# A change to a kernel

A Trainium2 kernel in raw Bass. Each change is traced through the code before it is run; then its result is given, and at the end why.

## The inputs

From the reference program:

~~~python
D_MODEL = 1024
BATCH = 1
SEQ = 512
DEPTH = 1
MIX_WIDTH = D_MODEL
N_MIXERS = 4
GROUP_WIDTH = MIX_WIDTH // N_MIXERS
HEADS_PER_GROUP = 4
HEAD_DIM = GROUP_WIDTH // HEADS_PER_GROUP
CONV_WIDTH = 31
MOBA_BLOCK = 256
MOBA_TOPK = 3
Q_CHUNK = 128
N_BUCKETS = 32
T5_MAX_DISTANCE = 128
POOL_WINDOWS = (2, 4, 8, 16)
N_POOL_GROUPS = len(POOL_WINDOWS)
POOL_GROUP_WIDTH = GROUP_WIDTH // N_POOL_GROUPS
SGU_CHUNK = 128
N_EXPERTS = 32
TOP_K = 4
D_FF = D_MODEL
SWIGLU_LIMIT = 7.0
SWIGLU_ALPHA = 1.702
EXPERT_BLOCK = 128
EPS = 1e-6
CONV_IN = 2 * GROUP_WIDTH
ATTN_IN = 3 * GROUP_WIDTH
POOL_IN = GROUP_WIDTH
SGU_IN = 2 * GROUP_WIDTH
CONV_OFF = 0
ATTN_OFF = CONV_OFF + CONV_IN
POOL_OFF = ATTN_OFF + ATTN_IN
SGU_OFF = POOL_OFF + POOL_IN
IN_WIDTH = SGU_OFF + SGU_IN
kernel_name = "hybrid_conv_moba_pool_sgu_moe"
_drawn_inputs = setup_inputs
def setup_inputs(seed: int = 0) -> dict:
    key = jax.random.key(seed)
    ks = jax.random.split(key, 28)
    f32 = jnp.float32
    def nrm(k, shape, scale):
        return jax.random.normal(k, shape, f32) * scale
    L, D, GW, H = DEPTH, D_MODEL, GROUP_WIDTH, HEADS_PER_GROUP
    return {
        'x': nrm(ks[0], (BATCH, SEQ, D), 1.0),
        'c': nrm(ks[1], (BATCH, D), 1.0),
        'w_mod': nrm(ks[2], (L, D, 6 * D), 0.5 * D ** -0.5),
        'b_mod': nrm(ks[3], (L, 6 * D), 0.02),
        'norm1_g': 1.0 + nrm(ks[4], (L, D), 0.05),
        'w_in': nrm(ks[5], (L, D, IN_WIDTH), D ** -0.5),
        'conv_w': nrm(ks[6], (L, CONV_WIDTH, GW), CONV_WIDTH ** -0.5),
        'conv_b': nrm(ks[7], (L, GW), 0.02),
        'conv_norm_g': 1.0 + nrm(ks[8], (L, GW), 0.05),
        'conv_norm_b': nrm(ks[9], (L, GW), 0.02),
        'rel_bias': nrm(ks[10], (N_BUCKETS, H), 0.3),
        'pool_w': nrm(ks[11], (L, N_POOL_GROUPS, POOL_GROUP_WIDTH, POOL_GROUP_WIDTH), POOL_GROUP_WIDTH ** -0.5),
        'pool_scale': 1.0 + nrm(ks[12], (L, GW), 0.05),
        'sgu_norm_g': 1.0 + nrm(ks[13], (L, GW), 0.05),
        'sgu_norm_b': nrm(ks[14], (L, GW), 0.02),
        'sgu_w': nrm(ks[15], (L, H, SGU_CHUNK, SGU_CHUNK), SGU_CHUNK ** -0.5),
        'sgu_b': 1.0 + nrm(ks[16], (L, H, SGU_CHUNK), 0.05),
        'mix_out_g': 1.0 + nrm(ks[17], (L, MIX_WIDTH), 0.05),
        'w_out': nrm(ks[18], (L, MIX_WIDTH, D), MIX_WIDTH ** -0.5),
        'norm2_g': 1.0 + nrm(ks[19], (L, D), 0.05),
        'router_w': nrm(ks[20], (L, D, N_EXPERTS), D ** -0.5),
        'router_b': nrm(ks[21], (L, N_EXPERTS), 0.01),
        'exp_w1': nrm(ks[22], (L, N_EXPERTS, D, 2 * D_FF), D ** -0.5),
        'exp_b1': nrm(ks[23], (L, N_EXPERTS, 2 * D_FF), 0.02),
        'exp_w2': nrm(ks[24], (L, N_EXPERTS, D_FF, D), D_FF ** -0.5),
        'exp_b2': nrm(ks[25], (L, N_EXPERTS, D), 0.02),
        'final_norm_g': 1.0 + nrm(ks[26], (D,), 0.05),
    }
def setup_inputs(seed=0):
    import zlib
    import numpy as np
    out = dict(_drawn_inputs(seed))
    spreads = {}
    factors = {'norm1_g': 2.842,
     'conv_b': 5.931,
     'conv_norm_g': 12.008,
     'conv_norm_b': 27.186,
     'pool_scale': 15.239,
     'sgu_norm_g': 31.628,
     'sgu_norm_b': 64.0,
     'sgu_b': 23.323,
     'mix_out_g': 3.122,
     'router_b': 22.847,
     'exp_b1': 8.0,
     'exp_b2': 23.769,
     'norm2_g': 2.673}
    for name, (base, spread) in spreads.items():
        noise = np.random.default_rng([zlib.crc32(name.encode()), seed]).standard_normal(out[name].shape)
        drawn = base * np.exp(spread * noise) if base else spread * noise
        out[name] = jnp.asarray(drawn.astype(out[name].dtype))
    for name, factor in factors.items():
        out[name] = (out[name] * factor).astype(out[name].dtype)
    return out
~~~

## The kernel

This version passes the check below. Parts that the changes do not touch are left out, as marked.

~~~python
import math
from contextlib import ExitStack
import numpy as np
import concourse.bass as bass
from concourse import mybir
ALU = mybir.AluOpType
# ... lines 7 to 12 stand in the diff
D, S = 1024, 512
NT = S // P
KC = D // P
GW, NH, HD = 256, 4, 64
TAPS = 31
PADT = TAPS - 1
NE, TOPK, DFF = 32, 4, 1024
LIM, ALPHA, EPS = 7.0, 1.702, 1e-6
MAXBLK = NE + S * TOPK // P
# ... lines 22 to 67 left out
def build(nc, a, consts_d, buckets_d, out_d):
    with ExitStack() as ctx:
        def sb(name, shape, dt=F32):
# ... lines 71 to 81 stand in the diff
        sguw_r = colsT[:, 5, :].rearrange("p (h j) -> p h j", h=NH)
        pc = sb("pc", [P, R_N + 2 * TAPS])
        taps = pc[:, R_N:R_N + 2 * TAPS]
        cond = sb("cond", [P, KC])
        mod = sb("mod", [P, 48])
        gs1 = sb("gs1", [P, KC])
        gs2 = sb("gs2", [P, KC])
        st = sb("st", [P, 160])
# ... lines 90 to 94 left out
        def view(kb, n):
            return arena[:, kb * 256:kb * 256 + n]
# ... lines 97 to 106 left out
        poolw = view(55, 2 * P).rearrange("p (c d) -> p c d", c=2)
        gate2 = view(56, D)
        bias_row = view(40, NDIST)[0:NH, :]
# ... lines 110 to 134 stand in the diff
        i8 = routing[:, 672:704].bitcast(U32).rearrange("p (t k) -> p t k", t=NT)
        i8f = routing[:, 704:736].rearrange("p (t k) -> p t k", t=NT)
        gk = routing[:, 736:752].rearrange("p (t k) -> p t k", t=NT)
        gsum = routing[:, 752:756]
        cnt = routing[:, 768:800]
# ... lines 140 to 150 stand in the diff
        cur_out = sb("cur_out", [P, 1], U32)
        cur_tok = sb("cur_tok", [P, 1], U32)
        cmp_be = view(0, MAXBLK * NE).rearrange("p (b e) -> p b e", b=MAXBLK)
        ps = ctx.enter_context(nc.psum_tensor("ps", [P, 8, 512], F32))
# ... lines 155 to 160 stand in the diff
        eps = cst[:, C_EPS:C_EPS + 1]
        def col(r):
            return pc[:, r:r + 1]
        l_cst, l_par, l_x, l_row, l_sgu = (sem("l_" + n) for n in ("cst", "par", "x", "row", "sgu"))
        l_w1 = [sem(f"l_w1_{k}") for k in range(KC)]
        l_w2 = [sem(f"l_w2_{c}") for c in range(4)]
        l_bt, l_x1, l_be, l_pw = (sem("l_" + n) for n in ("bt", "x1", "be", "pw"))
        l_fin = [sem(f"l_fin_{t}") for t in range(NT)]
        st_bias, st_h2, st_out = (sem("st_" + n) for n in ("bias", "h2", "out"))
        names = """e_act e_glu m_modA t_par c_par c_cond v_ss a_ss v_var a_sd v_xn t_bias c_bias v_mod0 m_mod0 c_mod t_hT a_hT
# ... lines 171 to 184 stand in the diff
        wout_r = a["w_out"].rearrange("l (c j p) n -> (l c) p j n", p=P, j=2)
        w1_r = a["exp_w1"].rearrange("l e (k p) n -> (l e) k p n", p=P)
        w2_r = a["exp_w2"].rearrange("l e (c p j) n -> (l e) c p (j n)", p=P, j=2)
        ys_r = ys_d.rearrange("(t p k) d -> t p (k d)", p=P, k=TOPK)
        out_r = out_d.rearrange("b (t p) d -> (b t) p d", p=P)
        N_PAR = 12
        def part(t):
            return slice(P * t, P * (t + 1))
# ... lines 193 to 199 left out
        def settle(eng):
            eng.wait_ge(s["v_tables"], 1)
        block = ctx.enter_context(nc.Block())
        @block.sync
        def _(sp):
# ... lines 205 to 222 left out
            for i in range(2 * KC):
# ... lines 224 to 228 left out
                else:
                    sp.dma_start(dst[:, 0, :], wmod_r[i - KC][:, 2, :]).then_inc(l_w2[i % 4], 16)
                    sp.dma_start(dst[:, 1, :], wmod_r[i - KC][:, 5, :]).then_inc(l_w2[i % 4], 16)
            for c in range(4):
                sp.wait_ge(s["g_added"], 2 * KC - 3 + c)
                sp.dma_start(w2_slots[:, c, :].rearrange("p (j n) -> p j n", j=2), wout_r[c]).then_inc(l_w2[c], 16)
            for k in range(KC):
                sp.wait_ge(s["p_proj"], NPROJ)
                sp.dma_start(w1_slots[:, k, :], w1_r[0, k]).then_inc(l_w1[k], 16)
# ... lines 238 to 257 stand in the diff
                    sp.dma_start(w2_slots[:, c, :], w2_r[e, c]).then_inc(l_w2[c], 16)
            ge0 = sp.value_load(bendi[0:1, 0:1], min_val=0, max_val=MAXBLK - 1)
            load_w1(1, ge0)
            with sp.Fori(2, NE) as e:
                ge_w1 = sp.value_load(bendi[0:1, bass.ds(e - 1, 1)], min_val=0, max_val=MAXBLK - 1)
                load_w1(e, ge_w1)
                ge_w2 = sp.value_load(bendi[0:1, bass.ds(e - 2, 1)], min_val=0, max_val=MAXBLK - 1)
                load_w2(e - 1, ge_w2)
# ... lines 266 to 280 stand in the diff
            for i, name in enumerate(("conv_norm_g", "conv_norm_b", "pool_scale", "sgu_norm_g", "sgu_norm_b")):
                pool.dma_start(lrows[:, i, :], a[name].to_broadcast([P, GW])).then_inc(l_row, 16)
            pool.dma_start(rb_sb[:], a["router_b"].to_broadcast([P, NE])).then_inc(l_row, 16)
# ... lines 284 to 299 left out
            for i in range(2 * KC):
# ... lines 301 to 303 left out
                if i % KC == 0:
                    nc.gpsimd.tensor_copy(acc12, w2_slots[:, i % 4, :]).then_inc(s["g_added"], 1)
                else:
                    pool.wait_ge(s["g_added"], i)
                    nc.gpsimd.tensor_tensor(acc12, acc12, w2_slots[:, i % 4, :], ALU.add).then_inc(s["g_added"], 1)
            pool.wait_ge(s["v_attO"], NA)
            pool.wait_ge(s["v_sguE"], 8)
# ... lines 311 to 316 stand in the diff
            pool.wait_ge(l_be, 96)
            nc.gpsimd.tensor_copy(b_bf, b_f32[0:96, :]).then_inc(s["g_bf"], 1)
            pool.wait_ge(s["g_bf"], 1)
            nc.gpsimd.tensor_tensor(b_f32[0:96, :], b_f32[0:96, :], b_bf, ALU.subtract).then_inc(s["g_bf"], 1)
            pool.wait_ge(s["g_bf"], 2)
            nc.gpsimd.tensor_copy(b_bf[32:64, :], b_f32[32:64, :]).then_inc(s["g_bf"], 1)
            nc.gpsimd.tensor_copy(b_bf[64:96, :], b_f32[64:96, :]).then_inc(s["g_bf"], 1)
            pool.wait_ge(s["g_bf"], 4)
            nc.gpsimd.tensor_tensor(b_f32[64:96, :], b_f32[64:96, :], b_bf[64:96, :], ALU.subtract).then_inc(s["g_bf"], 1)
            pool.wait_ge(s["g_bf"], 5)
            nc.gpsimd.tensor_copy(b_bf[64:96, :], b_f32[64:96, :]).then_inc(s["g_bf"], 1)
            def gather(g):
                pool.wait_ge(b_idx, g + 1)
                nc.gpsimd.tensor_copy(cur_tok[:], idx_tok[:, bass.ds(g, 1)]).then_inc(b_cur, 1)
                pool.wait_ge(b_cur, g + 1)
                pool.sem_inc(b_issued, 1)
                pool.indirect_dma_start(xg, None, h2_d, bass.IndirectOffsetOnAxis(ap=cur_tok[:], axis=0)).then_inc(b_gat, 16)
            def scatter(g):
                pool.wait_ge(b_yev, g + 2)
                nc.gpsimd.tensor_copy(cur_out[:], idx_out[:, bass.ds(g, 1)]).then_inc(b_curs, 1)
                pool.wait_ge(b_curs, g + 1)
                pool.sem_inc(b_issued, 1)
# ... lines 339 to 357 stand in the diff
            act.wait_ge(l_cst, 16)
            act.wait_ge(s["c_par"], 1)
            nc.scalar.activation(cond[:], pc[:, R_C:R_C + KC], ACT.Silu).then_inc(s["c_cond"], 1)
            act.wait_ge(l_x, 16)
            for t in range(NT):
                nc.scalar.activation(rows[:, t, :], x_sb[:, t, :], ACT.Square, accum_out=st[:, t:t + 1]).then_inc(s["a_ss"], 1)
            sq = [0]
# ... lines 365 to 373 left out
            for k in range(KC):
                act.wait_ge(s["t_hT"], k + 1)
                nc.scalar.activation(colsT[:, k, :], ps[:, k % 2, :], ACT.Identity, bias=mod[:, k:k + 1],
                                     scale=gs1[:, k:k + 1]).then_inc(s["a_hT"], 1)
            for i, (kind, n, _) in enumerate(PROJ):
# ... lines 379 to 390 left out
                if i >= 2:
                    c = i - 2
                    act.wait_ge(l_w2[c % 4], 16 * (c // 4 + 1) if c < KC else 32 * (c // 4))
                    nc.scalar.activation(w2_slots[:, c % 4, :], w2_slots[:, c % 4, :], ACT.Copy,
                                         scale=cond[:, c % KC:c % KC + 1]).then_inc(s["a_scaled"], 1)
# ... lines 396 to 399 left out
            def att_exp(i):
# ... lines 401 to 403 left out
                nc.scalar.activation(prob[:, i % 2, 0:n], prob[:, i % 2, 0:n], ACT.Exp, bias=st[:, 64 + i:65 + i],
                                     accum_out=st[:, 80 + i:81 + i]).then_inc(s["a_att"], 1)
# ... lines 406 to 420 left out
            for t in range(NT):
                for m in range(4):
                    nc.scalar.activation(sq_dump, rows[:, t, GW * m:GW * m + GW], ACT.Square,
                                         accum_out=st[:, 96 + 4 * t + m:97 + 4 * t + m]).then_inc(s["a_ss"], 1)
                    act.wait_ge(s["a_ss"], NT + 4 * t + m + 1)
            own_root(st[:, 112:128], st[:, 96:112], GW, NT + 16)
            for k in range(KC):
                act.wait_ge(s["t_mixT"], k + 1)
                nc.scalar.activation(colsT[:, k, :], ps[:, k % 2, :], ACT.Copy, scale=col(R_MIX + k)).then_inc(s["a_mixT"], 1)
            for t in range(NT):
                act.wait_ge(s["v_x1"], t + 1)
                nc.scalar.activation(rows[:, t, :], x1[:, t, :], ACT.Square, accum_out=st[:, 128 + t:129 + t]).then_inc(s["a_ss"], 1)
# ... lines 433 to 483 stand in the diff
        def _(dve):
            V = nc.vector
            chain = [0]
            def link(ins):
                chain[0] += 1
                ins.then_inc(s["v_chain"], 1)
                dve.wait_ge(s["v_chain"], chain[0])
# ... lines 491 to 535 left out
                V.tensor_copy(dst[q, 0:lag], src[q, 0:lag]).then_inc(s["v_chain"], 1)
# ... lines 537 to 625 left out
            for t in range(NT):
                r = rows[:, t, :].rearrange("p (m c) -> p m c", m=4)
                V.tensor_tensor(r, r, st[:, 112 + 4 * t:116 + 4 * t, None].to_broadcast([P, 4, GW]), ALU.mult).then_inc(s["v_mixed"], 1)
            for t in range(NT):
# ... lines 630 to 633 left out
                link(V.tensor_tensor(gated, po, gate1, ALU.mult))
                V.tensor_tensor(x1[:, t, :], x1[:, t, :], gated, ALU.add).then_inc(s["v_x1"], 1)
# ... lines 636 to 643 stand in the diff
            for t in range(NT):
                link(V.max(v8[:, t, :], lg[:, t, :]))
                link(V.max_index(i8[:, t, :], v8[:, t, :], lg[:, t, :]))
            link(V.tensor_copy(i8f, i8))
            V.tensor_tensor(gk, v8[:, :, 0:TOPK], v8[:, :, 0:1].to_broadcast([P, NT, TOPK]), ALU.subtract).then_inc(s["v_gexp"], 1)
# ... lines 649 to 674 left out
            for b in range(1, S // P):
                link(V.scalar_tensor_tensor(nblk, cnt, float(P * b), nblk, ALU.is_gt, ALU.add))
# ... lines 677 to 682 stand in the diff
                                 bstart[:, None, :].to_broadcast([P, NT, NE]), ALU.add))
            link(V.tensor_tensor(pos, pos, memb, ALU.mult))
            dve.wait_ge(s["g_bf"], 6)
# ... lines 686 to 692 left out
            last_b = dve.value_load(bendi[0:1, NE:NE + 1], min_val=0, max_val=MAXBLK - 2)
            def one_hot(g):
                e = dve.value_load(egi[0:1, bass.ds(g, 1)], min_val=0, max_val=NE - 1)
                dve.wait_ge(b_tab, g)
                for t in range(NT):
                    last = V.tensor_scalar(hot[:, t, :], slot_no, pos[:, t, bass.ds(e, 1)], None, ALU.is_equal)
                last.then_inc(b_hot, 1)
                dve.wait_ge(b_hot, g + 1)
                V.tensor_scalar(slot_no, slot_no, float(P), None, ALU.add).then_inc(b_chain, 1)
                dve.wait_ge(b_chain, g + 1)
            def table(g):
                dve.wait_ge(b_tab, g + 1)
                V.tensor_scalar(idx_out[:, bass.ds(g, 1)], ps[:, 6, 0:1], float(EMPTY), None, ALU.add)
                V.tensor_copy(idx_tok[:, bass.ds(g, 1)], ps[:, 6, 1:2])
                V.tensor_copy(gcol[:, bass.ds(g, 1)], ps[:, 6, 2:3]).then_inc(b_idx, 1)
# ... lines 708 to 761 stand in the diff
            def turn(bank, k, src, ev, done):
                for t in range(NT):
# ... lines 764 to 767 left out
            T.transpose(ps[:, 0, 0:R_N], parms[0:R_N, :], ident[0:R_N, 0:R_N]).then_inc(s["t_par"], 1)
            T.transpose(ps[:, 0, R_N:R_N + 2 * TAPS], taps_r, ident[0:2 * TAPS, 0:2 * TAPS]).then_inc(s["t_par"], 1)
# ... lines 770 to 880 left out
            last.then_inc(s["m_mod"], 1)
            pe.wait_ge(s["v_mixed"], NT)
            for k in range(KC):
                if k >= 2:
# ... lines 885 to 890 stand in the diff
                pe.wait_ge(l_w2[c], 112)
            for t in range(NT):
# ... lines 893 to 915 left out
            for t in range(NT):
                for j in range(t + 1):
                    T.matmul(ps[:, 3, NE * t:NE * t + NE], strict if j == t else ones, memb[:, j, :],
                             start=(j == 0), stop=(j == t))
# ... lines 920 to 999 stand in the diff
        "exp_w1", "exp_b1", "exp_w2", "exp_b2", "final_norm_g"]
# ... lines 1001 to 1017 left out
~~~

## The check

Each version is built for the chip and then run in the instruction-level simulator with its race detector on. The run must end, and the outputs must be finite and agree with the reference within bounds. A version can fail by a data race, a semaphore race, a deadlock, NaN or inf, wrong values, a read of memory that it has not written, or a refusal by the build. The simulator fills memory that was never written with NaN and refuses most reads of bytes that still belong to an earlier tile.

## Change 1, to the kernel above

~~~diff
--- before.py
+++ after.py
@@ -7,6 +7,7 @@
 ACT = mybir.ActivationFunctionType
 AX = mybir.AxisListType
 F32 = mybir.dt.float32
+F32R = mybir.dt.float32r
 BF16 = mybir.dt.bfloat16
 U32 = mybir.dt.uint32
 P = 128
@@ -71,11 +72,13 @@
             return ctx.enter_context(nc.sbuf_tensor(name, shape, dt))
         def sem(name):
             return ctx.enter_context(nc.semaphore(name))
-        w1_slots = sb("w1_slots", [P, KC, 2 * DFF])
-        w2_slots = sb("w2_slots", [P, 4, 2048])
+        hl_at = (nc.sbuf_base + 31) // 32 * 32
         rows = sb("rows", [P, NT, D])
         colsT = sb("colsT", [P, KC, S])
         arena = sb("arena", [P, 16384])
+        arena_at = hl_at + 32 * 1024
+        w1_slots = sb("w1_slots", [P, KC, 2 * DFF])
+        w2_slots = sb("w2_slots", [P, 4, 2048])
         cst = sb("cst", [P, C_N])
         parms, taps_r, sgub_r = colsT[:, 0, 0:P], colsT[0:2 * TAPS, 1, 0:P], colsT[0:NH, 2, 0:P]
         buckets = colsT[0:NBUCK + 1, 3:5, :].rearrange("p a s -> p (a s)")[:, 0:NDIST]
@@ -110,25 +113,32 @@
         dense = pT[:, 2:4, :].rearrange("p c s -> p (c s)")
         sqv = pT[:, 0:2, :].rearrange("p c s -> p (c s)")
         b_f32 = view(0, 3072)
-        b_bf = view(12, 1536).bitcast(BF16)[0:96, :]
+        gate2 = view(12, D)
         x1 = view(18, NT * D).rearrange("p (t c) -> p t c", t=NT)
-        gated = view(38, D)
-        sq_dump = view(42, GW)
-        g2row = view(46, D)
+        g2row = view(34, D)
+        gated = view(46, D)
         gate1 = view(50, D)
-        a_g, a_s, a_l = (view(4 * i, DFF) for i in range(3))
-        aT = view(34, D).rearrange("p (c s) -> p c s", c=KC)
-        xT = view(38, D).rearrange("p (c s) -> p c s", c=KC)
-        xg = view(42, D)
-        y_sb = view(46, D)
-        hot = view(50, NT * P).rearrange("p (t s) -> p t s", t=NT)
-        selA = view(52, P // 2).bitcast(BF16)
-        selB = arena[:, 52 * 256 + P // 2:52 * 256 + P].bitcast(BF16)
-        routing = view(60, 1024)
-        fin_g = rows[:, 0, :]
+        sq_dump = view(54, GW)
+        b_bf = view(57, 1536).bitcast(BF16)[0:96, :]
+        HI, LO = 0, 1
+        NRING = 3
+        w_ring = nc.alloc_sbuf_tensor_at("w_ring", [P, NRING, 2, 2048], F32R, offset=hl_at)
+        a_g, a_s, a_l = (view(16 + 4 * i, DFF) for i in range(3))
+        aT = nc.alloc_sbuf_tensor_at("aT", [P, 2, KC, P], F32R, offset=arena_at + 28 * 1024)
+        xT = nc.alloc_sbuf_tensor_at("xT", [P, 2, KC, P], F32R, offset=arena_at + 36 * 1024)
+        xg = view(44, D)
+        y_sb = view(48, D)
+        hot = view(52, NT * P).rearrange("p (t s) -> p t s", t=NT)
+        selA = view(54, P // 2).bitcast(BF16)
+        selB = arena[:, 54 * 256 + P // 2:54 * 256 + P].bitcast(BF16)
+        fin_x1 = w2_slots[:, :, 0:D]
+        fin_gate2 = w2_slots[:, 0, D:2 * D]
+        fin_g = w2_slots[:, 1, D:2 * D]
+        fin_sq = w2_slots[:, 2, D:2 * D]
+        routing = view(50, 1024)
         lg = routing[:, 0:NT * NE].rearrange("p (t e) -> p t e", t=NT)
         memb = routing[:, 128:256].rearrange("p (t e) -> p t e", t=NT)
-        pos = routing[:, 256:384].rearrange("p (t e) -> p t e", t=NT)
+        pos = view(63, 128).rearrange("p (t e) -> p t e", t=NT)
         eqk = routing[:, 384:512].rearrange("p (t e) -> p t e", t=NT)
         tmpk = routing[:, 512:640].rearrange("p (t e) -> p t e", t=NT)
         v8 = routing[:, 640:672].rearrange("p (t k) -> p t k", t=NT)
@@ -140,11 +150,11 @@
         nblk = routing[:, 800:832]
         bend = routing[:, 832:864]
         bstart = routing[:, 864:896]
-        slot_no = routing[:, 896:1024]
-        vtab = view(53, NT * NE * 4).rearrange("p (t e c) -> p t e c", t=NT, c=4)
+        slot_no = arena[:, 63 * 256 + 128:64 * 256]
+        vtab = view(55, NT * NE * 4).rearrange("p (t e c) -> p t e c", t=NT, c=4)
         egf = sb("egf", [P, MAXBLK])
         egi = sb("egi", [P, MAXBLK], U32)
-        bendi = sb("bendi", [P, NE + 1], U32)
+        bendi = sb("bendi", [P, NE + 2], U32)
         idx_out = sb("idx_out", [P, MAXBLK], U32)
         idx_tok = sb("idx_tok", [P, MAXBLK], U32)
         gcol = sb("gcol", [P, MAXBLK])
@@ -155,6 +165,8 @@
         bias_d = nc.dram_tensor("bias_scratch", [NH, NDIST], F32).ap()
         skew_d = nc.dram_tensor("skew_scratch", [NH, P, NDIST], F32).ap()
         h2_d = nc.dram_tensor("h2_scratch", [S, D], F32).ap()
+        x1_d = nc.dram_tensor("x1_scratch", [S, D], F32).ap()
+        g2_d = nc.dram_tensor("gate2_scratch", [1, D], F32).ap()
         ys_d = nc.dram_tensor("ys_scratch", [S * TOPK, D], F32).ap()
         ident = cst[:, C_ID:C_ID + P]
         ones = cst[:, C_ONES:C_ONES + P]
@@ -171,14 +183,16 @@
                    p_proj e_proj w1_free a_scaled g_added g_acc m_mod c_mod12 t_wmix c_wmix g_pw v_conv t_conv
                    v_convE v_poolT m_pool v_sgu m_sgu v_sguE s_att v_att a_att t_att a_attT o_att v_attO
                    v_cx a_silu v_mixed t_mixT a_mixT m_out v_x1 v_h2 t_h2T a_h2T m_lg v_gexp a_gexp v_memb m_rank
-                   v_tables g_bf v_chain v_conv_in""".split()
+                   v_tables g_bf v_chain t_rows2 credit""".split()
         s = {n: sem(n) for n in names}
-        (b_hot, b_tab, b_idx, b_gat, b_xps, b_xT, b_min, b_sig, b_hread, b_act, b_aps, b_aT, b_yev, b_sca,
+        h_w1, h_w2, d_w1, d_w2, p_w1, p_w2 = (sem(n) for n in ("h_w1", "h_w2", "d_w1", "d_w2", "p_w1", "p_w2"))
+        q_w1, q_w2 = sem("q_w1"), sem("q_w2")
+        st_x1, st_g2 = sem("st_x1"), sem("st_g2")
+        (b_hot, b_tab, b_idx, b_gat, b_xps, b_xH, b_xL, b_min, b_sig, b_hread, b_act, b_aps, b_aH, b_aL, b_yev, b_sca,
          b_selA, b_selB, b_chain, b_cur, b_curs, b_lin, b_issued) = (sem("b_" + n) for n in (
-             "hot", "tab", "idx", "gat", "xps", "xT", "min", "sig", "hread", "act", "aps", "aT", "yev",
+             "hot", "tab", "idx", "gat", "xps", "xH", "xL", "min", "sig", "hread", "act", "aps", "aH", "aL", "yev",
              "sca", "selA", "selB", "chain", "cur", "curs", "lin", "issued"))
-        w1_used, w2_used = sem("w1_used"), sem("w2_used")
-        f_sum, f_sq, f_sd, f_o = sem("f_sum"), sem("f_sq"), sem("f_sd"), sem("f_o")
+        f_ld, f_sum, f_sq, f_sd, f_o = (sem("f_" + n) for n in ("ld", "sum", "sq", "sd", "o"))
         x_rows = a["x"].rearrange("b (t p) d -> p (b t) d", p=P)
         wmod_r = a["w_mod"].rearrange("l (k p) (g n) -> (l k) p g n", p=P, g=6)
         win_r = a["w_in"].rearrange("l (k p) n -> (l k) p n", p=P)
@@ -238,20 +252,27 @@
             for t in range(NT):
                 sp.wait_ge(s["v_h2"], t + 1)
                 sp.dma_start(h2_d[part(t), :], rows[:, t, :]).then_inc(st_h2, 16)
+            for t in range(NT):
+                sp.dma_start(x1_d[part(t), :], x1[:, t, :]).then_inc(st_x1, 16)
+            sp.dma_start(g2_d, gate2[0:1, :]).then_inc(st_g2, 16)
             for c in range(4):
                 sp.wait_ge(s["m_out"], 2 * NT)
                 sp.dma_start(w2_slots[:, c, :], w2_r[0, c]).then_inc(l_w2[c], 16)
             sp.wait_ge(s["v_tables"], 1)
             def load_w1(e, ge):
                 for k in range(KC):
-                    sp.wait_ge(w1_used, ge * KC + (k + 1))
+                    sp.wait_ge(d_w1, ge * KC + (k + 1))
+                    settle(sp)
+                    sp.wait_ge(p_w1, ge * KC + (k + 1))
                     settle(sp)
                     sp.wait_ge(l_w1[k], 16 * (e + 2))
                     settle(sp)
                     sp.dma_start(w1_slots[:, k, :], w1_r[e, k]).then_inc(l_w1[k], 16)
             def load_w2(e, ge):
                 for c in range(4):
-                    sp.wait_ge(w2_used, ge * 4 + (c + 1))
+                    sp.wait_ge(d_w2, ge * 4 + (c + 1))
+                    settle(sp)
+                    sp.wait_ge(p_w2, ge * 4 + (c + 1))
                     settle(sp)
                     sp.wait_ge(l_w2[c], 16 * (e + 7))
                     settle(sp)
@@ -266,15 +287,25 @@
             ge_l = sp.value_load(bendi[0:1, NE - 2:NE - 1], min_val=0, max_val=MAXBLK - 1)
             load_w2(NE - 1, ge_l)
             last = sp.value_load(bendi[0:1, NE:NE + 1], min_val=0, max_val=MAXBLK - 2)
+            sp.wait_ge(d_w2, last * 4 + 8)
+            sp.wait_ge(p_w2, last * 4 + 8)
+            for c in range(4):
+                sp.wait_ge(l_w2[c], 16 * (NE + 7))
+            sp.wait_ge(st_x1, 16 * NT)
+            sp.wait_ge(st_g2, 16)
+            sp.dma_start(fin_x1, x1_d.rearrange("(t p) d -> p t d", p=P)).then_inc(f_ld, 16)
+            sp.dma_start(fin_gate2, g2_d.to_broadcast([P, D])).then_inc(f_ld, 16)
+            sp.dma_start(fin_g, a["final_norm_g"].rearrange("(l d) -> l d", l=1).to_broadcast([P, D])).then_inc(f_ld, 16)
             sp.wait_ge(b_sca, last * 16 + 16)
-            sp.wait_ge(w1_used, last * KC + 2 * KC)
+            sp.wait_ge(d_w1, last * KC + 2 * KC)
+            sp.wait_ge(p_w1, last * KC + 2 * KC)
             for k in range(KC):
                 sp.wait_ge(l_w1[k], 16 * (NE + 2))
             for t in range(NT):
                 sp.dma_start(w1_slots[:, 2 * t:2 * t + 2, :], ys_r[t].rearrange("p (a b) -> p a b", a=2)).then_inc(l_fin[t], 16)
             for t in range(NT):
                 sp.wait_ge(f_o, t + 1)
-                sp.dma_start(out_r[t], x1[:, t, :]).then_inc(st_out, 16)
+                sp.dma_start(out_r[t], fin_x1[:, t, :]).then_inc(st_out, 16)
             sp.wait_ge(st_out, 16 * NT)
         @block.gpsimd
         def _(pool):
@@ -311,6 +342,7 @@
             pool.dma_start(x1, x_rows).then_inc(l_x1, 16)
             pool.dma_start(gate1, a["b_mod"][:, 2 * D:3 * D].to_broadcast([P, D])).then_inc(l_x1, 16)
             pool.dma_start(g2row, a["b_mod"][:, 5 * D:6 * D].to_broadcast([P, D])).then_inc(l_x1, 16)
+            pool.wait_ge(s["m_mod"], 1)
             for j in range(3):
                 pool.dma_start(b_f32[32 * j:32 * j + 32, 0:2048], a["exp_b1"][0]).then_inc(l_be, 16)
                 pool.dma_start(b_f32[32 * j:32 * j + 32, 2048:3072], a["exp_b2"][0]).then_inc(l_be, 16)
@@ -339,19 +371,44 @@
                 pool.indirect_dma_start(ys_d, bass.IndirectOffsetOnAxis(ap=cur_out[:], axis=0), y_sb, None,
                                         bounds_check=S * TOPK - 1, oob_is_err=False).then_inc(b_sca, 16)
             pool.wait_ge(st_h2, 16 * NT)
-            pool.wait_ge(s["t_h2T"], KC)
-            pool.dma_start(fin_g, a["final_norm_g"].rearrange("(l d) -> l d", l=1).to_broadcast([P, D])).then_inc(l_x1, 16)
             pool.wait_ge(s["v_tables"], 1)
             last_b = pool.value_load(bendi[0:1, NE:NE + 1], min_val=0, max_val=MAXBLK - 2)
+            prev_b = pool.value_load(bendi[0:1, NE + 1:NE + 2], min_val=0, max_val=MAXBLK - 3)
+            Q = slice(1536, 2048)
+            def low_w1(g, k, off=0):
+                pool.wait_ge(h_w1, g * KC + (k + 1))
+                r = (k + off) % NRING
+                nc.gpsimd.tensor_tensor(w_ring[:, r, LO, Q], w1_slots[:, k, Q], w_ring[:, r, HI, Q].bitcast(F32),
+                                        ALU.subtract).then_inc(p_w1, 1)
+            def low_w2(g, c):
+                pool.wait_ge(h_w2, g * 4 + (c + 1))
+                r = (KC + c) % NRING
+                nc.gpsimd.tensor_tensor(w_ring[:, r, LO, Q], w2_slots[:, c, Q], w_ring[:, r, HI, Q].bitcast(F32),
+                                        ALU.subtract).then_inc(p_w2, 1)
+            def step(g, sca=True, w2=True, off=0):
+                for k in range(KC):
+                    low_w1(g, k, off)
+                    if k == 3 and sca:
+                        scatter(g - 2)
+                    if k == 5:
+                        gather(g + 1)
+                if w2:
+                    for c in range(4):
+                        low_w2(g - 1, c)
+                if sca:
+                    pool.wait_ge(b_sca, g * 16 - 16)
+                pool.wait_ge(b_gat, g * 16 + 32)
             gather(0)
+            pool.wait_ge(b_gat, 16)
             pool.wait_ge(b_xps, 1)
-            gather(1)
-            with pool.Fori(1, last_b + 1) as g:
-                pool.wait_ge(b_xps, g + 1)
-                pool.wait_ge(b_gat, g * 16 + 16)
-                gather(g + 1)
-                scatter(g - 1)
-                pool.wait_ge(b_sca, g * 16)
+            step(0, sca=False, w2=False, off=1)
+            step(1, sca=False)
+            with pool.Fori(2, last_b + 1) as g:
+                step(g)
+            scatter(prev_b)
+            for c in range(4):
+                low_w2(last_b, c)
+            pool.wait_ge(b_sca, last_b * 16)
             scatter(last_b)
         @block.scalar
         def _(act):
@@ -433,51 +490,88 @@
             own_root(st[:, 132:136], st[:, 128:132], D, 2 * NT + 16)
             for k in range(KC):
                 act.wait_ge(s["t_h2T"], k + 1)
-                nc.scalar.activation(colsT[:, k, :], ps[:, k % 2, :], ACT.Identity, bias=mod[:, 24 + k:25 + k],
-                                     scale=gs2[:, k:k + 1]).then_inc(s["a_h2T"], 1)
+                nc.scalar.activation(colsT[:, k, :], ps[:, k % 2, :], ACT.Copy).then_inc(s["a_h2T"], 1)
             act.wait_ge(s["v_gexp"], 1)
             nc.scalar.activation(gk[:], gk[:], ACT.Exp).then_inc(s["a_gexp"], 1)
             act.wait_ge(s["v_tables"], 1)
             last_b = act.value_load(bendi[0:1, NE:NE + 1], min_val=0, max_val=MAXBLK - 2)
-            def evac_xT(g):
+            prev_b = act.value_load(bendi[0:1, NE + 1:NE + 2], min_val=0, max_val=MAXBLK - 3)
+            def high_x(g):
                 act.wait_ge(b_xps, g + 1)
-                for k in range(KC):
-                    last = nc.scalar.activation(xT[:, k, :], ps[:, 6 + k // 4, P * (k % 4):P * (k % 4) + P], ACT.Identity,
-                                                bias=mod[:, 24 + k:25 + k], scale=gs2[:, k:k + 1])
-                last.then_inc(b_xT, 1)
-            def evac_aT(g):
-                act.wait_ge(b_aps, g + 1)
                 for j in range(2):
-                    last = nc.scalar.activation(aT[:, 4 * j:4 * j + 4, :], ps[:, 6 + j, :].rearrange("p (c q) -> p c q", c=4), ACT.Copy)
-                last.then_inc(b_aT, 1)
+                    last = nc.scalar.activation(xT[:, HI, 4 * j:4 * j + 4, :],
+                                                ps[:, 6 + j, :].rearrange("p (c q) -> p c q", c=4), ACT.Copy)
+                last.then_inc(b_xH, 1)
+            def high_a(n):
+                act.wait_ge(b_aps, n)
+                for j in range(2):
+                    last = nc.scalar.activation(aT[:, HI, 4 * j:4 * j + 4, :],
+                                                ps[:, 6 + j, :].rearrange("p (c q) -> p c q", c=4), ACT.Copy)
+                last.then_inc(b_aH, 1)
             def sigmoid(g):
                 for j in range(2):
                     act.wait_ge(b_min, g * 2 + (j + 1))
                     sl = slice(512 * j, 512 * j + 512)
                     nc.scalar.activation(a_s[:, sl], a_g[:, sl], ACT.Sigmoid, scale=ALPHA).then_inc(b_sig, 1)
-            def evac_y(g, wait_scatter):
-                act.wait_ge(w2_used, g * 4 + 8)
+            def evac_y(n, idx, wait_scatter=True):
+                act.wait_ge(q_w2, n * 4)
                 if wait_scatter:
-                    act.wait_ge(b_sca, g * 16)
+                    act.wait_ge(b_sca, idx * 16)
                 nc.scalar.activation(y_sb.rearrange("p (j n) -> p j n", j=2), ps[:, 4:6, :], ACT.Copy,
-                                     scale=gcol[:, bass.ds(g, 1)]).then_inc(b_yev, 1)
-            evac_xT(0)
-            sigmoid(0)
-            evac_xT(1)
-            evac_aT(0)
-            sigmoid(1)
-            evac_xT(2)
-            evac_y(0, False)
+                                     scale=gcol[:, bass.ds(idx, 1)]).then_inc(b_yev, 1)
+            def high_w1(g, k, e, off=0):
+                act.wait_ge(l_w1[k], e * 16 + 48)
+                nc.scalar.activation(w_ring[:, (k + off) % NRING, HI, :], w1_slots[:, k, :], ACT.Copy).then_inc(h_w1, 1)
+            def high_w2(g, c, e):
+                act.wait_ge(l_w2[c], e * 16 + 128)
+                nc.scalar.activation(w_ring[:, (KC + c) % NRING, HI, :], w2_slots[:, c, :], ACT.Copy).then_inc(h_w2, 1)
+            def expert(g):
+                return act.value_load(egi[0:1, bass.ds(g, 1)], min_val=0, max_val=NE - 1)
+            def step(g, last_y=True, tail=True, off=0):
+                e = expert(g)
+                if tail:
+                    e_before = expert(g - 1)
+                for k in range(KC):
+                    if k >= 3:
+                        act.wait_ge(q_w1, g * KC + (k - 2))
+                    elif last_y:
+                        act.wait_ge(q_w2, g * 4 + (k - 6))
+                    elif tail:
+                        act.wait_ge(q_w1, 6 + k)
+                    high_w1(g, k, e, off)
+                    if k == 2 and last_y:
+                        evac_y(g - 1, g - 2, wait_scatter=not (isinstance(g, int) and g <= 2))
+                    if k == 7 and tail:
+                        high_a(g)
+                if tail:
+                    for c in range(4):
+                        if c < 3:
+                            act.wait_ge(q_w1, g * KC + (6 + c))
+                        else:
+                            act.wait_ge(q_w2, g * 4 - 3)
+                        high_w2(g - 1, c, e_before)
+                high_x(g + 1)
+                sigmoid(g)
+            act.wait_ge(st_h2, 16 * NT)
+            act.wait_ge(st_g2, 16)
+            high_x(0)
+            step(0, last_y=False, tail=False, off=1)
+            step(1, last_y=False)
             with act.Fori(2, last_b + 1) as g:
-                evac_aT(g - 1)
-                sigmoid(g)
-                evac_xT(g + 1)
-                evac_y(g - 1, True)
-            evac_aT(last_b)
-            evac_y(last_b, True)
+                step(g)
+            evac_y(last_b, prev_b)
+            high_a(last_b + 1)
+            e_last = expert(last_b)
+            for c in range(4):
+                if c == 3:
+                    act.wait_ge(q_w2, last_b * 4 + 1)
+                else:
+                    act.wait_ge(q_w1, last_b * KC + (6 + c))
+                high_w2(last_b, c, e_last)
+            evac_y(last_b + 1, last_b)
             for t in range(NT):
                 act.wait_ge(f_sum, t + 1)
-                nc.scalar.activation(a_g, x1[:, t, :], ACT.Square, accum_out=st[:, t:t + 1]).then_inc(f_sq, 1)
+                nc.scalar.activation(fin_sq, fin_x1[:, t, :], ACT.Square, accum_out=st[:, t:t + 1]).then_inc(f_sq, 1)
                 act.wait_ge(f_sq, t + 1)
                 nc.scalar.activation(st[:, 4 + t:5 + t], st[:, t:t + 1], ACT.Sqrt, bias=eps, scale=1.0 / D).then_inc(f_sd, 1)
         @block.vector
@@ -636,8 +730,12 @@
                 dve.wait_ge(s["v_x1"], t + 1)
             dve.wait_ge(s["a_sd"], 5)
             link(V.reciprocal(st[:, 132:136], st[:, 132:136]))
-            for t in range(NT):
-                V.tensor_scalar(rows[:, t, :], x1[:, t, :], st[:, 132 + t:133 + t], None, ALU.mult).then_inc(s["v_h2"], 1)
+            dve.wait_ge(s["t_rows2"], 1)
+            for t in range(NT):
+                h2 = rows[:, t, :].rearrange("p (b n) -> p b n", b=2)
+                link(V.scalar_tensor_tensor(h2, x1[:, t, :].rearrange("p (b n) -> p b n", b=2), st[:, 132 + t:133 + t],
+                                            ps[:, 6:8, :], ALU.mult, ALU.mult))
+                V.tensor_tensor(h2, h2, ps[:, 0:2, :], ALU.add).then_inc(s["v_h2"], 1)
             dve.wait_ge(s["m_lg"], 1)
             link(V.tensor_tensor(lg, ps[:, 2, 0:NT * NE].rearrange("p (t e) -> p t e", t=NT),
                                  rb_sb[:, None, :].to_broadcast([P, NT, NE]), ALU.add))
@@ -677,6 +775,7 @@
             link(V.tensor_tensor_scan(bend, cst[:, C_ONES:C_ONES + NE], nblk, 0.0, ALU.mult, ALU.add))
             link(V.tensor_copy(bendi[:, 0:NE], bend))
             link(V.tensor_scalar(bendi[:, NE:NE + 1], bend[:, NE - 1:NE], 1.0, None, ALU.subtract))
+            link(V.tensor_scalar(bendi[:, NE + 1:NE + 2], bend[:, NE - 1:NE], 2.0, None, ALU.subtract))
             link(V.tensor_tensor(bstart, bend, nblk, ALU.subtract))
             link(V.tensor_scalar(bstart, bstart, float(P), 1.0, ALU.mult, ALU.add))
             link(V.tensor_tensor(pos, ps[:, 3, 0:NT * NE].rearrange("p (t e) -> p t e", t=NT),
@@ -708,54 +807,90 @@
             def select(dst, g, signal):
                 V.tensor_tensor(dst[0:96, :], cst[0:96, C_PM:C_PM + 1].to_broadcast([96, P]),
                                 egf[0:96, bass.ds(g, 1)].to_broadcast([96, P]), ALU.is_equal).then_inc(signal, 1)
-            def swiglu(g, first=False):
-                dve.wait_ge(w1_used, g * KC + 2 * KC)
+            def low_w1(g, k, off=0):
+                dve.wait_ge(h_w1, g * KC + (k + 1))
+                r = (k + off) % NRING
+                V.tensor_tensor(w_ring[:, r, LO, 0:1536], w1_slots[:, k, 0:1536], w_ring[:, r, HI, 0:1536].bitcast(F32),
+                                ALU.subtract).then_inc(d_w1, 1)
+            def low_w2(g, c):
+                dve.wait_ge(h_w2, g * 4 + (c + 1))
+                r = (KC + c) % NRING
+                V.tensor_tensor(w_ring[:, r, LO, 0:1536], w2_slots[:, c, 0:1536], w_ring[:, r, HI, 0:1536].bitcast(F32),
+                                ALU.subtract).then_inc(d_w2, 1)
+            def low_x(g):
+                dve.wait_ge(b_xH, g + 1)
+                V.tensor_tensor(xT[:, LO, :, :].rearrange("p c q -> p (c q)"), ps[:, 6:8, :].rearrange("p b n -> p (b n)"),
+                                xT[:, HI, :, :].bitcast(F32).rearrange("p c q -> p (c q)"), ALU.subtract).then_inc(b_xL, 1)
+            def low_a(n):
+                dve.wait_ge(b_aH, n)
+                V.tensor_tensor(aT[:, LO, :, :].rearrange("p c q -> p (c q)"), ps[:, 6:8, :].rearrange("p b n -> p (b n)"),
+                                aT[:, HI, :, :].bitcast(F32).rearrange("p c q -> p (c q)"), ALU.subtract).then_inc(b_aL, 1)
+            def clamp_glu(g):
+                dve.wait_ge(q_w1, g * KC + KC)
+                for j in range(2):
+                    V.tensor_scalar(a_g[:, 512 * j:512 * j + 512], ps[:, j, :], LIM, None, ALU.min).then_inc(b_min, 1)
+            def clamp_lin(g, first=False):
                 if not first:
                     dve.wait_ge(b_aps, g)
-                for j in range(2):
-                    sl = slice(512 * j, 512 * j + 512)
-                    V.tensor_scalar(a_g[:, sl], ps[:, j, :], LIM, None, ALU.min).then_inc(b_min, 1)
                 V.tensor_scalar(a_l.rearrange("p (b n) -> p b n", b=2), ps[:, 2:4, :], LIM, -LIM, ALU.min, ALU.max).then_inc(b_hread, 1)
-                dve.wait_ge(b_hread, g + 1)
-                dve.wait_ge(b_min, g * 2 + 2)
-                dve.wait_ge(b_sig, g * 2 + 1)
-                for j in range(2):
-                    sl = slice(512 * j, 512 * j + 512)
-                    V.scalar_tensor_tensor(a_l[:, sl], a_l[:, sl], 1.0, a_g[:, sl], ALU.add, ALU.mult).then_inc(b_lin, 1)
-                for j in range(2):
-                    sl = slice(512 * j, 512 * j + 512)
-                    dve.wait_ge(b_sig, g * 2 + (j + 1))
-                    dve.wait_ge(b_lin, g * 2 + (j + 1))
-                    V.tensor_tensor(a_l[:, sl], a_l[:, sl], a_s[:, sl], ALU.mult).then_inc(b_act, 1)
+            def swiglu(n):
+                dve.wait_ge(b_hread, n)
+                dve.wait_ge(b_min, n * 2)
+                V.scalar_tensor_tensor(a_l, a_l, 1.0, a_g, ALU.add, ALU.mult).then_inc(b_lin, 1)
+                dve.wait_ge(b_sig, n * 2)
+                dve.wait_ge(b_lin, n)
+                V.tensor_tensor(a_l, a_l, a_s, ALU.mult).then_inc(b_act, 1)
+            def step(g, tail=True, off=0):
+                for k in range(KC):
+                    low_w1(g, k, off)
+                    if k == 0:
+                        one_hot(g + 1)
+                    if k == 2 and tail:
+                        swiglu(g)
+                        if not (isinstance(g, int) and g < 2):
+                            dve.wait_ge(q_w2, g * 4 - 4)
+                        select(selB, g - 1, b_selB)
+                    if k == 4:
+                        table(g + 1)
+                    if k == 7 and tail:
+                        low_a(g)
+                if tail:
+                    for c in range(3):
+                        low_w2(g - 1, c)
+                clamp_glu(g)
+                if tail:
+                    low_w2(g - 1, 3)
+                clamp_lin(g, first=not tail)
+                low_x(g + 1)
+                select(selA, g + 1, b_selA)
             one_hot(0)
             table(0)
             select(selA, 0, b_selA)
-            one_hot(1)
-            table(1)
-            swiglu(0, first=True)
-            dve.wait_ge(w1_used, 2 * KC)
-            select(selA, 1, b_selA)
-            select(selB, 0, b_selB)
-            with dve.Fori(1, last_b + 1) as g:
-                one_hot(g + 1)
-                table(g + 1)
-                swiglu(g)
-                dve.wait_ge(w1_used, g * KC + 2 * KC)
-                select(selA, g + 1, b_selA)
-                dve.wait_ge(w2_used, g * 4 + 4)
-                select(selB, g, b_selB)
+            low_x(0)
+            dve.wait_ge(st_x1, 16 * NT)
+            step(0, tail=False, off=1)
+            step(1)
+            with dve.Fori(2, last_b + 1) as g:
+                step(g)
+            swiglu(last_b + 1)
+            dve.wait_ge(q_w2, last_b * 4)
+            select(selB, last_b, b_selB)
+            low_a(last_b + 1)
+            for c in range(4):
+                low_w2(last_b, c)
             for t in range(NT):
                 dve.wait_ge(l_fin[t], 16)
+                if t == 0:
+                    dve.wait_ge(f_ld, 48)
                 y4 = w1_slots[:, 2 * t:2 * t + 2, :].rearrange("p a (b n) -> p a b n", b=2)
                 link(V.tensor_tensor(y4[:, 0, :, :], y4[:, 0, :, :], y4[:, 1, :, :], ALU.add))
                 link(V.tensor_tensor(y4[:, 0, 0, :], y4[:, 0, 0, :], y4[:, 0, 1, :], ALU.add))
-                link(V.tensor_tensor(y4[:, 0, 0, :], y4[:, 0, 0, :], gate2, ALU.mult))
-                V.tensor_tensor(x1[:, t, :], x1[:, t, :], y4[:, 0, 0, :], ALU.add).then_inc(f_sum, 1)
-            dve.wait_ge(l_x1, 64)
+                link(V.tensor_tensor(y4[:, 0, 0, :], y4[:, 0, 0, :], fin_gate2, ALU.mult))
+                V.tensor_tensor(fin_x1[:, t, :], fin_x1[:, t, :], y4[:, 0, 0, :], ALU.add).then_inc(f_sum, 1)
             for t in range(NT):
                 dve.wait_ge(f_sd, t + 1)
                 link(V.reciprocal(st[:, 8 + t:9 + t], st[:, 4 + t:5 + t]))
-                V.scalar_tensor_tensor(x1[:, t, :], x1[:, t, :], st[:, 8 + t:9 + t], fin_g, ALU.mult, ALU.mult).then_inc(f_o, 1)
+                V.scalar_tensor_tensor(fin_x1[:, t, :], fin_x1[:, t, :], st[:, 8 + t:9 + t], fin_g, ALU.mult, ALU.mult).then_inc(f_o, 1)
         @block.tensor
         def _(pe):
             T = nc.tensor
@@ -885,6 +1020,10 @@
                     pe.wait_ge(s["a_mixT"], k - 1)
                 turn(k % 2, k, rows, None, s["t_mixT"])
             pe.wait_ge(s["a_mixT"], KC)
+            for k in range(KC):
+                for b, c in ((6, gs2[:, k:k + 1]), (0, mod[:, 24 + k:25 + k])):
+                    last = T.matmul(ps[:, b + k // 4, part(k % 4)], c.to_broadcast([P, P]), ident, start=True, stop=True)
+            last.then_inc(s["t_rows2"], 1)
             pe.wait_ge(s["c_mod12"], 3)
             pe.wait_ge(s["v_attO"], NA)
             for c in range(4):
@@ -920,80 +1059,97 @@
             for t in range(NT):
                 last = T.matmul(ps[:, 3, 128:128 + NE], ones, memb[:, t, :], start=(t == 0), stop=(t == NT - 1))
             last.then_inc(s["m_rank"], 1)
-            pe.nop().then_inc(w1_used, KC)
-            pe.nop().then_inc(w2_used, 4)
+            for used in (d_w1, p_w1):
+                pe.nop().then_inc(used, KC)
+            for used in (d_w2, p_w2):
+                pe.nop().then_inc(used, 4)
             pe.nop().then_inc(b_yev, 1)
             pe.wait_ge(s["v_tables"], 1)
             last_b = pe.value_load(bendi[0:1, NE:NE + 1], min_val=0, max_val=MAXBLK - 2)
             def expert(g):
                 return pe.value_load(egi[0:1, bass.ds(g, 1)], min_val=0, max_val=NE - 1)
-            def table(g):
+            def table(g, first=False):
                 e = expert(g)
                 pe.wait_ge(b_hot, g + 1)
-                pe.wait_ge(b_xT, g)
+                if not first:
+                    pe.wait_ge(b_xL, g)
                 for t in range(NT):
                     last = T.matmul(ps[:, 6, 0:4], hot[:, t, :], vtab[:, t, bass.ds(e, 1), :].rearrange("p e c -> p (e c)"),
                                     start=(t == 0), stop=(t == NT - 1))
                 last.then_inc(b_tab, 1)
-            def turn_rows(g, first=False):
+            def turn_rows(g):
                 pe.wait_ge(b_gat, g * 16 + 16)
                 pe.wait_ge(b_idx, g + 1)
-                if not first:
-                    pe.wait_ge(b_aT, g - 1)
                 for k in range(KC):
                     last = T.transpose(ps[:, 6 + k // 4, part(k % 4)], xg[:, P * k:P * k + P], ident)
                 last.then_inc(b_xps, 1)
-            def turn_act(g):
-                pe.wait_ge(b_act, g * 2 + 2)
+            def turn_act(n):
+                pe.wait_ge(b_act, n)
                 for i in range(KC):
                     last = T.transpose(ps[:, 6 + i // 4, part(i % 4)],
                                        a_l.rearrange("p (c q j) -> p c j q", c=4, j=2)[:, i // 2, i % 2, :], ident)
                 last.then_inc(b_aps, 1)
-            def up(g, e, first=False):
+            def up(g, tail=True, off=0):
                 pe.wait_ge(b_selA, g + 1)
-                pe.wait_ge(b_xT, g + 1)
-                if not first:
+                pe.wait_ge(b_xL, g + 1)
+                if tail:
                     pe.wait_ge(b_hread, g)
                 for n in range(4):
                     T.matmul(ps[:, n, :], selA[0:96, :], b_bf[:, 512 * n:512 * n + 512], start=True, stop=False)
                 for k in range(KC):
-                    pe.wait_ge(l_w1[k], e * 16 + 48)
+                    r = (k + off) % NRING
+                    pe.wait_ge(h_w1, g * KC + (k + 1))
+                    for x in (HI, LO):
+                        for n in range(4):
+                            T.matmul(ps[:, n, :], xT[:, x, k, :], w_ring[:, r, HI, 512 * n:512 * n + 512], start=False, stop=False)
+                    pe.wait_ge(d_w1, g * KC + (KC + k + 1))
                     for n in range(4):
-                        last = T.matmul(ps[:, n, :], xT[:, k, :], w1_slots[:, k, 512 * n:512 * n + 512],
+                        if n == 3:
+                            pe.wait_ge(p_w1, g * KC + (KC + k + 1))
+                        last = T.matmul(ps[:, n, :], xT[:, HI, k, :], w_ring[:, r, LO, 512 * n:512 * n + 512],
                                         start=False, stop=(k == KC - 1))
-                    last.then_inc(w1_used, 1)
-                    if k == 1:
+                    last.then_inc(q_w1, 1)
+                    if k == 0:
                         table(g + 1)
-                    if k == 4 and not first:
+                    if k == 4 and tail:
                         pe.wait_ge(b_idx, g + 2)
-                        turn_act(g - 1)
-            def down(g, e, first=False):
-                pe.wait_ge(b_selB, g + 1)
-                pe.wait_ge(b_aT, g + 1)
+                        turn_act(g)
+            def down(n, first=False):
+                pe.wait_ge(b_selB, n)
+                pe.wait_ge(b_aL, n)
                 if not first:
-                    pe.wait_ge(b_yev, g + 1)
-                for n in range(2):
-                    T.matmul(ps[:, 4 + n, :], selB[0:96, :], b_bf[:, 2048 + 512 * n:2560 + 512 * n], start=True, stop=False)
+                    pe.wait_ge(b_yev, n)
+                for j in range(2):
+                    T.matmul(ps[:, 4 + j, :], selB[0:96, :], b_bf[:, 2048 + 512 * j:2560 + 512 * j], start=True, stop=False)
                 for c in range(4):
-                    pe.wait_ge(l_w2[c], e * 16 + 128)
-                    for j in range(2):
-                        for n in range(2):
-                            last = T.matmul(ps[:, 4 + n, :], aT[:, 2 * c + j, :],
-                                            w2_slots[:, c, 1024 * j + 512 * n:1024 * j + 512 * n + 512],
-                                            start=False, stop=(c == 3 and j == 1))
-                    last.then_inc(w2_used, 1)
+                    r = (KC + c) % NRING
+                    pe.wait_ge(h_w2, n * 4 + (c - 3))
+                    for x, w in ((HI, HI), (LO, HI), (HI, LO)):
+                        if w == LO:
+                            pe.wait_ge(d_w2, n * 4 + (c + 1))
+                        for j in range(2):
+                            for h in range(2):
+                                if w == LO and j == 1 and h == 1:
+                                    pe.wait_ge(p_w2, n * 4 + (c + 1))
+                                at = 1024 * j + 512 * h
+                                last = T.matmul(ps[:, 4 + h, :], aT[:, x, 2 * c + j, :], w_ring[:, r, w, at:at + 512],
+                                                start=False, stop=(c == 3 and w == LO and j == 1))
+                    last.then_inc(q_w2, 1)
             pe.wait_ge(s["g_bf"], 6)
-            table(0)
-            turn_rows(0, first=True)
-            up(0, expert(0), first=True)
-            turn_rows(1, first=True)
-            with pe.Fori(1, last_b + 1) as g:
-                up(g, expert(g))
+            table(0, first=True)
+            turn_rows(0)
+            up(0, tail=False, off=1)
+            turn_rows(1)
+            up(1)
+            turn_rows(2)
+            down(1, first=True)
+            with pe.Fori(2, last_b + 1) as g:
+                up(g)
                 turn_rows(g + 1)
-                down(g - 1, expert(g - 1))
-            pe.wait_ge(b_xT, last_b + 2)
-            turn_act(last_b)
-            down(last_b, expert(last_b))
+                down(g)
+            pe.wait_ge(b_xL, last_b + 2)
+            turn_act(last_b + 1)
+            down(last_b + 1)
 _OUTS = [((1, S, D), "float32")]
 _INS = ["x", "c", "w_mod", "b_mod", "norm1_g", "w_in", "conv_w", "conv_b", "conv_norm_g", "conv_norm_b", "rel_bias", "pool_w",
         "pool_scale", "sgu_norm_g", "sgu_norm_b", "sgu_w", "sgu_b", "mix_out_g", "w_out", "norm2_g", "router_w", "router_b",
~~~

### Trace

1. Hunks in order.
   - F32R is named. `rows`, `colsT` and `arena` are placed first from `hl_at`, with the w slots after them.
   - Views move: gate2, g2row, gated, b_bf, a_g/a_s/a_l, xg, y_sb, hot, selA/selB, vtab, pos, slot_no, routing. `w_ring`, `aT` and `xT` are fixed-offset F32R tensors. fin_* lie in w2_slots.
   - `bendi` gains a column. x1_d and g2_d are new. Semaphores h/d/p/q_w1/w2, b_xH/xL, b_aH/aL, t_rows2 and f_ld are new.
   - SP: stores x1 and gate2, waits on d_/p_ for weight reloads, and loads the fin data.
   - Pool: an m_mod wait, low parts of columns 1536:2048, gather and scatter inside `step`.
   - ACT: high parts into the ring, high_x, high_a, evac_y.
   - DVE: h2 affine from banks 6,7 and 0,1; low parts; reordered swiglu.
   - PE: rows2 broadcast matmuls; three-term products; `turn_rows` loses its `b_aT` wait.

2. Layout. rows 16 KiB, colsT 16 and arena 64 are contiguous. The ring is 3·2·2048·4 = 48 KiB: slot 0 = rows, slot 1 = colsT, slot 2 = arena 0–16. Then a_g/a_s/a_l take 16–28, aT 28–36, xT 36–44, xg 44–48, y_sb 48–52, hot 52–54, sel 54, vtab 55–57, b_bf 57–63, pos and slot_no 63–64. These do not overlap. Routing 50–54 lies under y_sb and hot, which are written after its last use.

3. Do first ring writes hit live data? ACT waits `st_h2` 64 and `st_g2` 16, so rows and gate2 are stored. a_g lies over x1, and DVE waits `st_x1` 64 before step(0). colsT and b_f32 are behind v_tables and g_bf 6. The new `pool.wait_ge(s["m_mod"], 1)` puts the `b_f32` loads and the copies into `b_bf` behind PE's `m_mod` matmuls. The position of acc12 is left out.

4. rows2. lhsT = a column broadcast and rhs = ident give out[m,n] = c[n] in banks 6,7 and 0,1. Banks 0,1 were drained by a_mixT 8. The banks of the w_out product are left out. DVE waits `t_rows2` before reading.

5. Ring reuse. For g=0, off=1 gives slots 1,2,0,1,2,0,1,2; g=1 starts at 0. The occupant three items back must be done:
   - k≥3: q_w1 ≥ 8g+k−2, exact.
   - g=1, k=0: q_w1 ≥ 6, item k=5 of g=0 in slot 0, exact.
   - g≥2, k=0: q_w2 ≥ 4g−6, which is c=1 of down(g−1), slot 0, exact.
   - w2 c=0: q_w1 ≥ 8g+6 (k=5, slot 2); c=3: q_w2 ≥ 4g−3.
   - Epilogue c=0 in slot 2: its q_w1 wait names an older item, while down(L) c=3 was the occupant. `evac_y(last_b, prev_b)` has already waited q_w2 ≥ 4L, so this closes.

6. Seeds. `d_w1` gets 8 from a PE nop and the rest from DVE. Can a wait be met by either? The first DVE increment follows h_w1, high_x(0), b_xps 1 and turn_rows(0), all after the nop. Reload for e with ge = bend[e−1] waits 8·ge+k+1, which is the last block's read of slot k. The Pool side has the same chain.

7. Scatter and y. evac_y(g−1, g−2) makes b_yev = g. scatter(g−2) waits g, and down(g) waits g. b_sca ≥ 16(g−1) ends step g. `prev_b` = L−1 follows L−2 from the loop. Counts agree. gather(g+1) overwrites xg after high_x(g), hence after turn_rows(g).

8. Banks 6,7 are shared by table, turn_act and turn_rows. Who guards each handover?
   - low_x(g) to table(g+1): `pe.wait_ge(b_xL, g)` with the shifted index. It holds.
   - table(g+1) to turn_act(g): `pe.wait_ge(b_idx, g + 2)`. It holds.
   - turn_act(g) to turn_rows(g+1): the former `pe.wait_ge(b_aT, g - 1)` is gone. Remaining are `pe.wait_ge(b_gat, g * 16 + 16)` and `pe.wait_ge(b_idx, g + 1)`.

9. Question: does something else order high_a and low_a before turn_rows? Run g=1.
   - PE up(1), k=4: q_w1 is incremented, b_idx ≥ 3, turn_act(1) writes banks 6,7, b_aps = 1. Then k=5, 6, 7.
   - For k=7 PE needs h_w1 ≥ 16, d_w1 ≥ 24 and p_w1 ≥ 24.
   - ACT: `high_w1(g, k, e, off)` for k=7 makes h_w1 = 16, and only afterwards `if k == 7 and tail: high_a(g)` reads banks 6,7.
   - DVE: `low_w1(g, k, off)` for k=7 makes d_w1 = 24, and only afterwards `low_a(g)` waits b_aH 1 and reads `ps[:, 6:8, :]`.
   - Pool: low_w1(1,7) makes p_w1 = 24 and touches neither b_aH nor b_aL.
   So every count that releases PE's k=7 precedes both reads in its own engine's program.

10. Then turn_rows(2) needs b_gat ≥ 48 and b_idx ≥ 3. gather(2) is issued by Pool at k=5 after b_idx 3, which DVE's table(2) sets at k=4. Neither chain passes through b_aH or b_aL. PE therefore issues eight transposes into banks 6,7 with nothing ordering them after ACT's high_a(1) or DVE's low_a(1). The first `b_aL` wait is in down(1), after turn_rows(2). The Trainium skill's PSUM page states that two engines on one bank and quadrant at once raise a collision, and that accesses must be semaphore-guarded by bank.

11. Could timing hide it? After d_w1 = 24 PE has four matmuls of k=7 left. ACT must do two copies, then DVE a 1024-column subtract from PSUM after b_aH. Even where the orders happen to suit, there is no edge for the detector. Step 2 and a middle trip g=10 repeat the pattern: d_w1 ≥ 96 against b_aL 10. The epilogue has no later turn_rows and is clean.

12. Remaining places. xT: high_x(g+1) follows turn_rows(g+1), after up(g) on PE. aT: high_a(g) follows q_w2 ≥ 4g−4. a_l: clamp_lin(g) waits b_aps g. selB waits q_w2 ≥ 4g−4. Banks 0–3: up(g) waits b_hread g. The fin loads wait d_w2 and p_w2 at 4L+8, and ys loads wait d_w1 and p_w1 at 8L+16. PE's waits at k=4 form no cycle with DVE, because DVE's table(g+1) needs only the PE table issued after k=0.

13. Weighing. The ring and counter arithmetic closes. The open place is banks 6,7 between turn_act(g) with its two readers and turn_rows(g+1), unordered from g=1 on every schedule. Wrong values could follow, but the unordered access should be reported first. A build refusal over F32R operands has no printed line supporting it. The forecast is a data race in PSUM.

Verdict before the run: it fails with a data race (chance of passing: 5 in 100).

### Result

The version failed with a data race.

~~~text
PsumBankConflict: PSUM bank conflict (core 0): PE WRITE(ps) and the earlier DVE READ(ps) both use PSUM bank 6, partitions 0-31, and nothing orders them: the earlier instruction is DVE instruction #336 and engine PE is only synchronized with DVE instructions through #335.
Prior Instruction I-2288 : DVE TensorTensor wait:S[b_aH]>=1 out=[dt.float32r@aT_50_set+1024:[[2048, 128], [1, 1024]]] in=[dt.float32@ps_set+3072:[[4096, 128], [1, 1024]], dt.float32@aT_50_set:[[2048, 128], [1, 1024]]] op=AluOpType.subtract  update:S[b_aL]++1
Current Instruction I-3658 :  PE Matmult wait:S[b_idx]>=3 out=[dt.float32@ps_set+3072:[[4096, 128], [1, 128]]] in=[dt.float32@cst_set:[[776, 128], [1, 128]], dt.float32@arena_set+11264:[[16384, 128], [1, 128]]] start_tensor_calc=True stop_tensor_calc=True is_transpose=True tile_size=(128, 128) tile_position=(0, 0) 
~~~

## Trying a fix

Steps 8 to 10 found this: DVE #336 (I-2288) is low_a(1) reading bank 6, and PE's I-3658 is turn_rows(2), holding only b_idx>=3. Restoring the dropped handover as b_aL at g - 1, skipped for blocks 0 and 1, orders both readers first.

~~~diff
--- before.py
+++ after.py
@@ -1079,4 +1079,6 @@
                 last.then_inc(b_tab, 1)
             def turn_rows(g):
+                if not (isinstance(g, int) and g < 2):
+                    pe.wait_ge(b_aL, g - 1)
                 pe.wait_ge(b_gat, g * 16 + 16)
                 pe.wait_ge(b_idx, g + 1)
~~~

`low_a(n)` raises b_aL to n after waiting for ACT's b_aH, so one wait covers both readers of banks 6 and 7. No cycle appears: high_a and low_a need only b_aps from turn_act at k=4 and ring slots freed before k=7. The count g - 1 matches turn_act(g - 1). The remaining risk is a later fault that this early stop hid, in the loop or the final loads; a pass is likely. Chance of passing: 86 in 100.

The patched version passed the check.

The run confirms that the restored wait closes the conflict, and no second fault shows; it was not run on a chip. It cures the fault and gives up the overlap of `turn_rows(g)` with `low_a(g - 1)`. The forecast's "need only b_aps" and ring slots is false: `dve.wait_ge(q_w2, g * 4 - 4)` also precedes `low_a(g)` in the loop, but `down(g - 1)` precedes `up(g)`, so no cycle follows.

## Why change 1 failed

The rule comes from the Trainium skill's PSUM page: accesses of two engines must be ordered per bank and quadrant. Before the change, `pe.wait_ge(b_aT, g - 1)` in `turn_rows` held the row transposes until banks 6 and 7 had been evacuated. By that page an overlap on a chip raises PSUM_COLLISION and gives wrong reads. The transposes may also replace activations before the `aT` LO part is formed (not run).

The trace in hindsight. Steps 8 to 10 decided it, and the pair that they name is the reported one. Step 3 left the position of acc12 open and step 4 the banks of the w_out product, both on left-out lines; the patched version keeps both as they are and passes. The ACT read `high_a(1)` of step 10 is equally unordered by the code, but the message shows only the DVE read. Step 11's "four matmuls" is a minimum: when `d_w1` reaches its count, PE may still have some of the eight matmuls with the HI weights of k=7 to issue. Step 12's "needs only" is too narrow: on DVE the `h_w1` waits of `low_w1(g, 0)` to `low_w1(g, 4)`, the waits of `swiglu(g)` and the `q_w2` wait also precede `table(g + 1)`. Of PE they need at most `down(g - 1)` and k=1 of `up(g)`, so no cycle follows. The ring arithmetic of step 5 and the counters of steps 6, 7 and 12 stand unchanged in the patched version.

To carry over. When a change moves or renames the semaphores around a shared PSUM bank, check that each later access to the same bank and quadrant is still ordered after every earlier access of another engine; a count that an engine posts before its own access does not cover that access.
